# A change to a kernel

A Trainium2 kernel in raw Bass. Each change is traced through the code before it is run; then its result is given, and at the end why.

## The inputs

From the reference program:

~~~python
D_MODEL = 1024
BATCH = 1
SEQ = 512
DEPTH = 2
HEAD_DIM = 64
BLOCK = 128
A_HEADS = 8
A_KV = 2
WINDOW = 128
B_HEADS = 8
B_KV = 2
GRID_W = 64
C_WIDTH = 512
C_GROUPS = 4
C_GROUP_DIM = C_WIDTH // C_GROUPS
CHUNK = 128
N_BRANCH = 3
BRANCH_WIDTH = 512
ROPE_THETA = 10000.0
MEM_LEN = 256
X_HEADS = 4
X_HEAD_DIM = 128
X_WIDTH = X_HEADS * X_HEAD_DIM
D_FF = 2816
CONV_W = 3
ALPHA = (2 * DEPTH) ** 0.25
BETA = (8 * DEPTH) ** -0.25
LN_EPS = 1e-5
RMS_EPS = 1e-6
A_Q_W = A_HEADS * HEAD_DIM
A_KV_W = A_KV * HEAD_DIM
B_Q_W = B_HEADS * HEAD_DIM
B_KV_W = B_KV * HEAD_DIM
IN_SIZES = (A_Q_W, A_KV_W, A_KV_W, B_Q_W, B_KV_W, B_KV_W, 2 * C_WIDTH, N_BRANCH * D_MODEL)
D_IN = sum(IN_SIZES)
N_EVEN = (DEPTH + 1) // 2
N_ODD = DEPTH // 2
EPS = 1e-6
A_HEADS_2 = 4
A_WIDTH = D_MODEL // 2
HEAD_DIM_2 = A_WIDTH // A_HEADS_2
IDX_HEADS = 16
IDX_DIM = 64
TOPK_MAX = 256
Q_BLOCK = 128
ROPE_THETA_2 = 500000.0
POOL_WINDOWS = (2, 4, 8, 16)
B_WIDTH = D_MODEL - A_WIDTH
IN_AB = sum(AB_SIZES)
def setup_inputs(seed=0):
    out = dict(first_inputs(seed))
    for name, value in second_inputs(seed + 1).items():
        if name != "x":
            out[name + "_2"] = value
    return out
def setup_inputs(seed=0):
    import zlib
    import numpy as np
    out = dict(_drawn_inputs(seed))
    spreads = {}
    factors = {'b_gate': 3.674,
     'a_sink': 8.0,
     'b_q_gain': 8.0,
     'b_k_gain': 8.0,
     'c_ln_g': 7.98,
     'c_ln_b': 7.997,
     'c_bs': 8.0,
     'f_conv_b': 4.037,
     'norm_cross_2': 8.0,
     'norm_mem_2': 5.796,
     'a_q_norm_2': 8.0,
     'a_k_norm_2': 8.0,
     'conv_b_in_2': 5.536,
     'conv_dw_b_2': 3.269,
     'conv_ln_b_2': 6.31,
     'cross_q_norm_2': 8.0,
     'cross_k_norm_2': 8.0}
    for name, (base, spread) in spreads.items():
        noise = np.random.default_rng([zlib.crc32(name.encode()), seed]).standard_normal(out[name].shape)
        drawn = base * np.exp(spread * noise) if base else spread * noise
        out[name] = __import__('jax').numpy.asarray(drawn.astype(out[name].dtype))
    for name, factor in factors.items():
        out[name] = (out[name] * factor).astype(out[name].dtype)
    return out
~~~

## The kernel

This version passes the check below. Parts that the changes do not touch are left out, as marked.

~~~python
import numpy as np
import concourse.bass as bass
from concourse import mybir
from contextlib import ExitStack
F32 = mybir.dt.float32
F32R = mybir.dt.float32r
ALU = mybir.AluOpType
ACT = mybir.ActivationFunctionType
AX = mybir.AxisListType
S = 512
D = 1024
NT = 4
# ... lines 13 to 37 left out
MIXER2, CONVMOD = 6, 9
NRAW = 3
NR = 5
LOOK = 4
HEAD = 4
TAIL = 3
LEAD = 1
LEADT = 1
NU = 14480
PEC = (3, 4, 5, 6, 7)
SHIFTS = 9
SEMS = (
    "mm", "pe_at", "w_hi", "x_hi", "act_ev", "w_lo", "x_lo", "dve_ev", "pool_ev",
    "d_w0", "d_w1", "d_w2", "d_xt0", "d_xt1", "d_xt2", "d_xt3",
    "d_xt4", "d_xt5", "d_xt6", "d_xt7", "d_par", "d_cst", "d_gain0", "d_gain1", "d_sink",
    "d_gb0", "d_gb1", "d_lg", "d_lb", "d_bs", "d_ws", "d_mem", "d_row0", "d_row1", "d_pw", "d_band",
    "d_back0", "d_back1", "d_back2", "d_back3", "d_park0", "d_park1", "d_park2", "d_park3",
    "d_hs", "d_ph0", "d_ph1", "d_ys", "d_yb", "d_tz0", "d_tz1", "d_tz2", "d_tz3",
    "d_sw0", "d_sw1", "d_sw2",
    "d_out0", "d_out1", "d_out2", "d_out3", "d_out4", "d_out5", "d_out6", "d_out7",
)
class Events:
    def __init__(self, known, handles):
        self.known, self.handles = known, handles
        self.at, self.n = {}, dict.fromkeys(SEMS, 0)
    def up(self, sem, *names, by=1):
        self.n[sem] += by
        for name in names:
            assert name not in self.at, name
            self.at[name] = (sem, self.n[sem])
        return self.handles[sem], by
    def __getitem__(self, name):
# ... lines 70 to 78 left out
    def wait_ge(self, handle, value):
        if value and self.seen.get(str(handle), 0) < value:
            self.seen[str(handle)] = value
            if self.e is not DRY:
                self.e.wait_ge(handle, value)
# ... lines 84 to 107 left out
class Seven:
    def __init__(self, si, ph, pairs):
        self.si, self.ph, self.pairs = si, ph, tuple(pairs)
# ... lines 111 to 123 left out
def drive(*gens):
    live = [[g, r] for g, r in gens]
    while live:
        for item in list(live):
            for _ in range(item[1]):
                try:
                    next(item[0])
# ... lines 131 to 133 left out
def together(*gens):
    live = list(gens)
    while live:
        for g in list(live):
            try:
                next(g)
# ... lines 140 to 142 left out
def beside(main, *others):
    for _ in main:
        for g, r in others:
            for _ in range(r):
                next(g, None)
def chain(*fs):
    for f in fs:
        yield from f()
class Script:
    def __init__(self, plan):
# ... lines 153 to 162 left out
        self.raws = [j for j, d in enumerate(self.units) if d[0] != "seven"]
        self.raw = {j: r for r, j in enumerate(self.raws)}
    def add(self, *item):
        self.items.append(item)
    def take(self):
        b, before = self.free.pop(0)
# ... lines 169 to 173 left out
    def prefetch(self, i):
# ... lines 175 to 177 left out
        while self.split < min(i + 1 + LOOK, self.rel + NR, len(units)):
            if units[self.split][0] == "seven":
                _, F, q, c = units[self.split]
# ... lines 181 to 192 left out
    def gemm(self, G, evac, head=False, tail=None, fine=False):
        G.grp = [self.take() for _ in range(G.nout)]
        outs = list(range(G.nout))
        steps, q = [], min(HEAD, G.nu)
        if head:
            groups = [((0,), (0, 1)), ((1,), (2, 3))] if G.orient == "F" else [((t,), (t,)) for t in range(NT)]
            for n, (part, tiles) in enumerate(groups):
# ... lines 200 to 220 left out
        last = {s[0]: j for j, s in enumerate(steps)}
        for j, s in enumerate(steps):
# ... lines 223 to 228 left out
            if s[0] == "held":
                while self.held:
# ... lines 231 to 238 left out
            if ks[-1] == G.nk - 1 and part in (None, 1) and tail is None:
                for o in os_:
                    evac(o)
# ... lines 242 to 245 left out
    def ev(self, G):
        def evac(o):
            self.add("ev", G, o)
            self.give(G.grp[o])
        return evac
    def step_rest(self, n=1):
        for _ in range(n):
            if self.rest:
# ... lines 254 to 258 left out
                elif kind == "ln":
# ... lines 260 to 262 left out
    def rests(self):
        while self.rest:
# ... lines 265 to 268 left out
    def turn_upto(self, t):
        while any(kind == "turn" and tt <= t for kind, _, tt in self.rest):
# ... lines 271 to 282 left out
    def norm(self, si, t):
        if si <= 5:
            self.add("ln", si, t)
        if si >= 5:
            self.add("rms", si, t)
    def residual(self, si, name, idx, nk, op, norm=True, first=True, base=0):
        for hf in range(2):
            pieces = ((name, idx, hf * 512, hf * 512 + 512),)
            G = Gemm(si, "res", (hf, first, norm), nk, pieces, op, "T", 4, base=base)
            if not (norm and hf == 1):
                yield from self.gemm(G, self.ev(G))
                continue
            if si == 11:
                for t in range(NT):
                    self.add("store", 0, t)
                def last(t):
                    self.add("ev", G, t)
                    self.give(G.grp[t])
                    self.add("store", 1, t)
                yield from self.gemm(G, None, tail=last)
                continue
            self.last_res = G
            def tail(t):
# ... lines 306 to 310 left out
                else:
                    late = [("ln", si, 2), ("turn", si, 2), ("norm", si, 3)] if si in (2, 5) else \
                        [("ln", si, 2), ("norm", si, 3), ("turn", si, 2)]
                    self.rest = [("turn", si, 1)] + late + [("turn", si, 3)]
            yield from self.gemm(G, None, tail=tail)
# ... lines 316 to 335 left out
    def last_pairs(self, si, name, l):
# ... lines 337 to 351 left out
        def finish(t):
            if si == 11:
                for hf, G in enumerate(halves):
                    self.add("ev", G, t)
                    self.give(G.grp[t])
                    self.add("store", hf, t)
# ... lines 358 to 368 left out
        for t in range(2):
            part(t, 1)
            finish(t)
# ... lines 372 to 408 left out
    def attend(self, A, put, hold=False):
        n = len(A.items)
        grp, later, no = {}, [], 0
# ... lines 412 to 463 left out
    def mixer1(self, l):
# ... lines 465 to 483 left out
        def projB():
# ... lines 485 to 488 left out
            yield from self.gemm(G, self.ev(G), fine=True)
            G = Gemm(si, "v", l, 8, (("w_in", l, 2048, 2560),), "x", "T", 4)
            yield from self.gemm(G, self.ev(G), fine=True)
            while "sg" not in flag:
                yield
            for mgp in range(2):
                yield from gate(0, mgp)
            while "mg" not in flag:
                yield
            for mgp in range(2):
                yield from merge(0, mgp)
            for mgp in range(2):
                yield from gate(1, mgp)
        def last():
            for mgp in range(2):
                yield from merge(1, mgp, False)
            for mgp in range(2):
                yield from gate(2, mgp, False)
                for step, _ in enumerate(merge(2, mgp, False)):
# ... lines 508 to 516 left out
        def proA():
            for t in range(NT):
                self.add("rope", l, "A", t)
                yield
                turn("A", t)
        def proB():
            while "gotB" not in flag or "u" not in flag:
                yield
            for n in range(NT + 3):
                if 2 <= n <= NT + 1:
                    self.add("rope", l, "B", n - 2)
                if 1 <= n <= NT:
                    self.add("head_scale", l, n - 1)
                if n < NT:
                    self.add("head_norm", l, n)
# ... lines 532 to 536 left out
        def chunks():
            for t in range(NT):
                self.add("chunk_ln", l, t)
# ... lines 540 to 554 left out
        for _ in range(len(AA.items)):
            for steps in (first, normed, pb):
                next(steps, None)
        for _ in range(6):
            for steps in (first, second, pb):
                next(steps, None)
        flag.add("mg")
        for n, _ in enumerate(second):
            if n % 3 < 2:
                next(pb, None)
# ... lines 565 to 572 left out
    def cross1(self, l):
        si = 3 * l + CROSS
        self.add("gb_loads", si)
        G = Gemm(si, "xk", l, 8, (("x_wkv", l, 0, 512),), "mem", "F", 4, width=256)
        self.step_rest()
        for _ in self.gemm(G, self.ev(G)):
            self.step_rest()
        G = Gemm(si, "xv", l, 8, (("x_wkv", l, 512, 1024),), "mem", "T", 2)
        for _ in self.gemm(G, self.ev(G)):
# ... lines 582 to 587 left out
    def ffn(self, si, l):
# ... lines 589 to 591 left out
        up, down = ("f_w_up", "f_w_down") if one else (None, "ffn_w_down_2")
# ... lines 593 to 600 left out
        def made(pair, seven=None, per=(0, 0, 0, 0), loads={}):
            for step, _ in enumerate(ups(2 * pair)):
                if step in loads:
                    self.add("down_load", *loads[step], l)
# ... lines 605 to 609 left out
                for _ in range(per[step] if seven else 0):
                    next(seven, None)
# ... lines 612 to 614 left out
        F = [Seven(si, ph, range(3 * ph, 3 * ph + 3)) for ph in range(3)]
# ... lines 616 to 618 left out
        for ph in range(2):
            products, pair = self.seven(F[ph]), 3 * ph + 3
            made(pair, products, (0, 4, 4, 2))
            made(pair + 1, products, (2, 2, 0, 0), {n + 2: (F[ph + 1], F[ph], pair + n) for n in range(2)})
            made(pair + 2, loads={0: (F[ph + 1], F[ph], pair + 2)})
# ... lines 624 to 626 left out
        for _ in products:
            if self.soon:
                self.add(*self.soon.pop(0))
        while self.soon:
            self.add(*self.soon.pop(0))
        drive((self.last_pairs(si, down, l), 1))
    def mixer2(self):
# ... lines 634 to 637 left out
        def part(kind, tag, c0, c1, orient="T", nout=4, head=False, count=None):
# ... lines 639 to 641 left out
            def evac(o):
# ... lines 643 to 645 left out
            return self.gemm(G, evac, head=head)
        def queries(cg):
            for t in range(NT):
                while n_iq[cg] <= t:
# ... lines 650 to 659 left out
        def keys():
            while not n_ik[0]:
                yield
            for kind in ("ik_back", "ik_turn"):
# ... lines 664 to 666 left out
                for _ in range(3):
                    yield
        def scores(cg):
            while cg not in turned:
# ... lines 671 to 687 left out
        def choose():
            for group in ((1,), (2, 3)):
                while any(t not in scored for t in group):
# ... lines 691 to 698 left out
        def project():
            for which in range(2):
                yield from part("mq", which, which * 512, which * 512 + 512, count=n_q)
            yield from part("mu", 0, 1536, 2048, count=n_u)
            while 0 not in pro:
                yield
            yield from part("mv", 0, 1024, 1536)
        def turns():
            while len(scored) < NT:
                yield
            steps = [(which, t) for which in range(2) for t in range(NT)]
            for n in range(len(steps) + 4):
                if n < len(steps):
                    while n_q[steps[n][0]] < NT:
# ... lines 713 to 724 left out
        def pools():
            while n_u[0] < NT:
# ... lines 727 to 743 left out
        for _ in products:
            for steps, n in ((side, 3 if 0 in turned and len(scored) < NT else 2), (chooser, 7 if len(pro) == 2 else 3), (pool, 1)):
                for _ in range(n):
                    next(steps, None)
        beside(side, (chooser, 2))
        A = Att(("M", 0), si, 4, 128, 512, lambda t: (0, t + 1))
        def gated():
            steps = self.attend(A, self.put(A))
            for t, _ in A.items:
                while t not in picked:
                    yield
                yield next(steps)
            yield from steps
        drive((gated(), 1), (pool, 1), (chooser, 2))
        self.resid2(si, "w_out_ab_2", 0, "m2", True)
    def resid2(self, si, name, idx, op, mem):
        for n, _ in enumerate(self.residual(si, name, idx, 8, op)):
            if mem and n == 0:
                self.add("mem2_load", si + 1)
            if mem and n == 4:
                self.add("mem2_split", si + 1)
                self.add("mem2_low", si + 1)
    def convmod(self):
        si = CONVMOD
        gain = ("n_mix", 8)
        ready = set()
        def proj():
            for m in (0, 2, 4, 6):
# ... lines 772 to 775 left out
                def evac(o, m=m, ev=ev):
                    ev(o)
                    if o >= 2:
                        ready.add(m + o - 2)
                yield from self.gemm(G, evac, head=m == 0)
            self.last_cin = G
        def convs():
            for pair in ((0, 1), (2,)):
                while any(m not in ready for m in pair):
                    yield
                if 7 in ready:
# ... lines 787 to 789 left out
                for j in range(30):
                    self.add("conv", pair, j)
                    n += len(pair)
                    if n >= (4 if 7 not in ready else 6):
                        n = 0
                        yield
            self.add("conv_join", 2)
        def on_pe():
            while 0 not in ready:
                yield
            self.add("mem2_load", si + 1)
            self.add("tz_load", 0)
            yield
            yield
            self.add("mem2_split", si + 1)
# ... lines 805 to 832 stand in the diff
        self.add("conv_start")
        drive((proj(), 1), (convs(), 1), (on_pe(), 1))
        later = []
        self.add("c2_loads", 1)
        ahead = self.cross2_raw(1, 0, True, later)
        def fill(n):
            for _ in range(n):
                next(ahead, None)
        self.add("conv_mean", self.conv_g, 2, False, False)
        self.add("conv_mean", self.conv_g, 6, False, False)
        fill(2)
# ... lines 844 to 870 left out
        for evac in later:
            evac()
        self.resid2(si, "conv_w_out_2", 0, "conv", False)
    def cross2_raw(self, l, j, fine=False, later=None):
        si = 6 + 3 * l + CROSS
        name, op, n, gain = (("cross_wk_2", "mem", 2, "n_mem") if j < 2 else ("cross_wq_2", "x", 4, "n_cross"))
        G = Gemm(si, "craw", (l, j), 8, ((name, l, j % 2 * 512, j % 2 * 512 + 512),), op, "T", n, gain=(gain, l * 8))
        ev = self.ev(G)
        def evac(o):
            ev(o)
            self.got[l, j] = o + 1
        return self.gemm(G, evac if later is None else lambda o: later.append(lambda: evac(o)), fine=fine)
    def cross2(self, l):
        si = 6 + 3 * l + CROSS
        gm = ("n_mem", l * 8)
        if l == 0:
            self.add("c2_loads", l)
        def keys(j):
            for t in range(2):
                while self.got[l, j] <= t:
                    yield
                self.add("c_norm", l, j, t)
            for _ in range(3):
# ... lines 894 to 897 left out
        def queries(j):
            for t in range(NT):
                while self.got[l, j] <= t:
# ... lines 901 to 907 left out
        def values(cg):
            G = Gemm(si, "cval", (l, cg), 8, (("cross_wv_2", l, cg * 512, cg * 512 + 512),), "mem", "T", 2, gain=gm)
            return self.gemm(G, self.ev(G))
        def memory():
            if l == 0:
                yield from self.cross2_raw(l, 0)
            yield from self.cross2_raw(l, 1)
            yield from values(0)
        both = chain(lambda: keys(0), lambda: keys(1))
        beside(memory(), (both, 1), (self.rests(), 1))
        self.turn_upto(NT)
        drive((self.cross2_raw(l, 2), 1), (both, 1))
        drive((self.cross2_raw(l, 3), 1), (queries(2), 1))
        drive((values(1), 1), (queries(3), 1))
        A = Att(("C", l), si, 4, 256, 256, lambda t: (0, 2), group=2)
# ... lines 923 to 929 stand in the diff
        self.parked = nc.dram_tensor("park", (S, D), F32, kind="Internal").ap()
        self.hs = nc.dram_tensor("phase_in", (len(PEC), 128, S), F32, kind="Internal").ap()
        self.ys = nc.dram_tensor("phase_out", (len(PEC), 128, S), F32, kind="Internal").ap()
        sb = lambda n, s, d=F32: ctx.enter_context(nc.sbuf_tensor(n, s, d))
        self.x = sb("x", [128, NT, D])
        self.xh, self.xl = sb("xh", [128, 8, S], F32R), sb("xl", [128, 8, S], F32R)
        self.ah, self.al = sb("ah", [128, 12, S], F32R), sb("al", [128, 12, S], F32R)
        self.wr = sb("wr", [128, NRAW, 1024])
        self.wh, self.wl = sb("wh", [128, NR, 1024], F32R), sb("wl", [128, NR, 1024], F32R)
        self.gb = sb("gb", [128, 2, D])
        self.cst, self.par = sb("cst", [128, NCST]), sb("par", [128, NPAR])
# ... lines 941 to 997 left out
        self.hT = u(0, 3 * 542).rearrange("p (k s) -> p k s", k=3)
        self.hP = [u(1626 + 512 * q, 512) for q in range(len(PEC))]
        self.ph = [u(12016 + 544 * q, 544).rearrange("p (g t) -> p g t", g=4) for q in range(2)]
        self.halo = u(12016, 1088).rearrange("p (g t) -> p g t", g=8)[:, :, 0:8]
        self.yst = [u(13104 + 512 * q, 512) for q in range(2)]
# ... lines 1003 to 1047 left out
    def mraw(self, si):
        return self.mraws2[si == CONVMOD + 1]
# ... lines 1050 to 1078 left out
def rope_views(m, br, t):
# ... lines 1080 to 1083 left out
    src, dst = v(m.qk3[br][:, t, :]), v(m.ro[br][t % 2])
    tmp = [m.tmp[br][:, q * 320:(q + 1) * 320].rearrange("p (h g f) -> p h g f", h=10, g=g) for q in range(4)]
    cos, sin = bc(m.c("cos" + br)[:, t * 32:t * 32 + 32]), bc(m.c("sin" + br)[:, t * 32:t * 32 + 32])
    return src[:, :, :, 0, :], src[:, :, :, 1, :], dst[:, :, :, 0, :], dst[:, :, :, 1, :], tmp, cos, sin
def tensor_program(m, sc, ev, pe):
# ... lines 1089 to 1095 left out
    def mm(G, u, outs, part, fin):
# ... lines 1097 to 1102 left out
        for o in outs:
# ... lines 1104 to 1108 left out
            for kk, k in enumerate(G.ks(u)):
                xh, xl, kb = m.xh, m.xl, k
                if G.op == "x":
                    if G.si == 0:
                        pe.wait_ge(*ev["xt", k])
                    else:
                        for t in tiles:
                            pe.wait_ge(*ev["xs", G.si, t, k // 4 * 4])
                elif G.op == "mg":
                    pe.wait_ge(*ev["merged", G.si, k])
                elif G.op == "mem":
                    pe.wait_ge(*ev["mem", G.si])
# ... lines 1121 to 1151 left out
                for q, (lw, rw) in enumerate(seq):
# ... lines 1153 to 1160 left out
    def smm(F, q, c):
        j = F.slot[q, c]
        pe.wait_ge(*ev["w_lo", j])
        for tt in range(2):
# ... lines 1165 to 1168 left out
            if q in AFTER:
                pe.wait_ge(*ev["sev", F.si, F.ph, AFTER[q], tt])
            for kk, pair in enumerate(F.chunks[c]):
# ... lines 1172 to 1176 left out
                for n, (lw, rw) in enumerate(((hh, wh), (hh, wl), (hl, wh))):
                    i = pe.e.matmul(ps[:, :], lw, rw, start=g not in opened, stop=whole and n == 2, skip_group_check=True)
                    opened.add(g)
            names = [("grp7", F.si, F.ph, q, tt)] if whole else []
# ... lines 1181 to 1184 left out
    def turn_x(si, t, j, g):
        ps = begin(g)
        pe.wait_ge(*ev["d_cst"])
        src = m.slot(si, t) if si >= 6 else m.x[:, t, :]
        pe.wait_ge(*ev["xn" if si >= 6 else "ln", si, t])
        for q in range(4):
            i = pe.e.transpose(ps[:, tile(q)], src[:, tile(j + q)], ident)
        i.then_inc(*ev.up("pe_at", ("grp", g), ("turned", si, t, j)))
    def qk_turn(l, br, t, part, g):
        ps = begin(g)
        pe.wait_ge(*ev["d_cst"])
        src = m.kd[br][t % 2] if part else m.ro[br][t % 2]
# ... lines 1197 to 1202 left out
        for q in range(n):
            i = pe.e.transpose(ps[:, tile(q)], src[:, tile(q)], ident)
        i.then_inc(*ev.up("pe_at", ("grp", g), ("qk_turned", l, br, t, part)))
    def qk(A, i, g):
# ... lines 1207 to 1231 left out
        for q, (lw, rw) in enumerate(pairs):
            ins = pe.e.matmul(ps[:, 0:w], lw, rw, start=q == 0, stop=q == len(pairs) - 1)
        ins.then_inc(*ev.up("pe_at", ("grp", g)))
    def pt(A, i, g):
# ... lines 1236 to 1238 left out
        src = m.pbuf(A, i)
        n = src.shape[-1] // 128
        for q in range(n):
            ins = pe.e.transpose(ps[:, tile(q)], src[:, tile(q)], ident)
        ins.then_inc(*ev.up("pe_at", ("grp", g), ("p_turned", A.name, i)))
    def pv(A, i, g):
# ... lines 1245 to 1251 left out
        src = m.ptbuf(A, i)
# ... lines 1253 to 1268 left out
    def oput(A, t, c, no, g):
# ... lines 1270 to 1272 left out
        src = m.obuf(A, no)
# ... lines 1274 to 1276 left out
    def chunk(l, c, g):
        ps = begin(g)
        pe.wait_ge(*ev["d_ws", l])
        for n in range(NT):
            pe.wait_ge(*ev["chunk_ln", l, n])
# ... lines 1282 to 1318 left out
    def pool_sum(c, g):
        ps = begin(g)
        pe.wait_ge(*ev["d_band"])
        for t in range(NT):
            pe.wait_ge(*ev["mu", t])
            src = m.mut[:, t, tile(c)]
# ... lines 1325 to 1336 left out
    def conv_pe(ch, q, g, bank):
        if g == 0:
            begin(bank)
            pe.wait_ge(*ev["phase_in", ch])
# ... lines 1341 to 1345 left out
        i.then_inc(*ev.up("pe_at", ("tz_used", n), *([("grp", bank), ("phase_used", q)] if g == 3 else [])))
    def conv_mean(g, ch, start, stop):
# ... lines 1348 to 1350 left out
        pe.wait_ge(*ev["conv_y", ch])
# ... lines 1352 to 1356 left out
        for ch in range(8):
# ... lines 1358 to 1379 left out
    does = dict(mm=mm, smm=smm, turn_x=turn_x, qk_turn=qk_turn, qk=qk, pt=pt, pv=pv, oput=oput, chunk=chunk, iq_turn=iq_turn,
# ... lines 1381 to 1385 left out
def scalar_program(m, sc, ev, act):
# ... lines 1387 to 1395 left out
    def split_seven(j):
        _, F, q, c = sc.units[j]
# ... lines 1398 to 1439 left out
    def rms(si, t):
        ss, rs = m.st[:, 240 + t:241 + t], m.st[:, 244 + t:245 + t]
        if si == 5:
            act.wait_ge(*ev["ln", si, t])
# ... lines 1444 to 1465 left out
    def mem2_split(si):
# ... lines 1467 to 1473 left out
    def head_norm(l, t):
# ... lines 1475 to 1526 left out
    def evac(G, o):
# ... lines 1528 to 1596 left out
        elif G.kind == "cin" and o < 2:
# ... lines 1598 to 1600 left out
            if m0 >= 4:
                act.wait_ge(*ev["hT", m0 - 4 + o])
            act.e.activation(m.th[(m0 + o) % 4], ps[:, :], ACT.Tanh, bias=m.hbc[:, m0 + o:m0 + o + 1], scale=0.5) \
                .then_inc(*ev.up("act_ev", done, ("th", m0 + o)))
        elif G.kind == "craw":
# ... lines 1606 to 1613 left out
            src = ps[:, :] if on_act or j < 2 else m.craw(l, j)[:, o, :]
# ... lines 1615 to 1666 left out
    def conv_pe_ev(ch, q, bank):
        ps = psum(bank)
        if q >= 2:
            act.wait_ge(*ev["d_ys", q - 2])
# ... lines 1671 to 1673 left out
        i.then_inc(*ev.up("act_ev", ("free", bank), ("conv_ps", ch)))
    def conv_var(g):
        for ch in range(8):
# ... lines 1677 to 1692 left out
    does = dict(xt=xt, split=split, hid_hi=hid_hi, turn_x=turn_x, rms=rms, merged=merged, mem_load=mem_load, mem2_split=mem2_split,
                head_norm=head_norm, qk_turn=qk_turn, qk=qk, pt=pt, on=on, oput=oput, chunk=chunk, ev=evac,
# ... lines 1695 to 1699 left out
def vector_program(m, sc, ev, dve):
# ... lines 1701 to 1714 left out
    def split_seven(j):
        _, F, q, c = sc.units[j]
# ... lines 1717 to 1757 left out
    def sev(F, q, tt):
        ps = bk[sc.bank[F.home[HOME[q]][tt]]]
        dve.wait_ge(*ev["grp7", F.si, F.ph, q, tt])
# ... lines 1761 to 1763 left out
        for n, (half, hf) in enumerate(PART[q]):
            t = 2 * half + tt
            xs = m.x[:, t, hf * 512:hf * 512 + 512]
# ... lines 1767 to 1791 left out
    def turn_x(si, t, j, g):
        ps = bk[sc.bank[g]]
        dve.wait_ge(*ev["xs_hi", si, t, j])
        dve.e.tensor_tensor(m.xl[:, j:j + 4, tile(t)], four(ps), m.xh[:, j:j + 4, tile(t)].bitcast(F32), ALU.subtract) \
            .then_inc(*ev.up("x_lo", ("free", g), ("xs", si + 1, t, j)))
    def ln(si, t):
# ... lines 1798 to 1809 left out
        dve.e.scalar_tensor_tensor(x, x, rs, m.gb[:, 1, :], ALU.mult, ALU.add) \
            .then_inc(*ev.up("dve_ev", ("ln", si, t)))
# ... lines 1812 to 1815 left out
    def mem_split(si):
        dve.wait_ge(*ev["mem_hi", si])
        dve.e.tensor_tensor(m.meml, m.mraw(si).rearrange("p (k s) -> p k s", k=8), m.memh.bitcast(F32), ALU.subtract) \
            .then_inc(*ev.up("x_lo", ("mem", si)))
# ... lines 1820 to 1822 left out
    def head_norm(l, t):
# ... lines 1824 to 1826 left out
    def head_scale(l, t):
# ... lines 1828 to 1831 left out
    def rope(l, br, t):
        x1, x2, d1, _, tmp, cos, sin = rope_views(m, br, t)
# ... lines 1834 to 1926 left out
    def chunk_ln(l, t):
# ... lines 1928 to 1939 left out
        dve.e.scalar_tensor_tensor(x, x, rs, m.lb, ALU.mult, ALU.add).then_inc(*ev.up("dve_ev", ("chunk_ln", l, t)))
# ... lines 1941 to 1954 left out
    def evac(G, o):
        g = G.grp[o]
        done = ("free", g)
        if G.kind == "res":
            hf, first, norm = G.tag
            xs = m.x[:, o, hf * 512:hf * 512 + 512]
# ... lines 1961 to 1968 left out
            else:
                dve.e.tensor_tensor(xs, xs, ps[:, :], ALU.add).then_inc(*ev.up("dve_ev", done, name))
            if G.si < 6 and norm and hf == 0:
                own()
                dve.e.bn_stats(m.st[:, o * 16:o * 16 + 6], xs).then_inc(*ev.up("dve_ev"))
# ... lines 1974 to 2026 left out
        elif G.kind == "cin":
# ... lines 2028 to 2032 left out
            else:
                ps = psum(g)
                dve.wait_ge(*ev["th_half", f])
                if f < 3:
                    i = dve.e.scalar_tensor_tensor(m.hT[:, f, 30:542], ps[:, :], m.p("cv_bin", f, 1), th, ALU.add, ALU.mult)
                else:
                    i = dve.e.scalar_tensor_tensor(m.in_time(m.hP[f - 3]), m.by_four(ps[:, :]), m.p("cv_bin", f, 1),
                                                   m.by_four(th), ALU.add, ALU.mult)
                i.then_inc(*ev.up("dve_ev", done, ("hT", f)))
# ... lines 2042 to 2063 left out
    def rope_in_place(src, nh, half, cs, t, scratch, *names):
        cos = m.c("cos" + cs)[:, t * half:t * half + half].unsqueeze(1).broadcast_to([128, nh, half])
        sin = m.c("sin" + cs)[:, t * half:t * half + half].unsqueeze(1).broadcast_to([128, nh, half])
        v, n = heads(src, nh), nh * half
# ... lines 2068 to 2141 left out
    def conv_start():
# ... lines 2143 to 2145 left out
        dve.e.memset(m.hT[:, :, 0:30], 0.0).then_inc(*ev.up("dve_ev", "conv_zero"))
    def conv0(pair):
        dve.wait_ge(*ev["conv_zero"])
        for ch in pair:
            dve.wait_ge(*ev["hT", ch])
            dve.e.tensor_scalar(m.cacc[ch], m.hT[:, ch, 30:542], m.p("dw_w", ch * 31 + 30, 1), m.p("dw_b", ch, 1),
                                ALU.mult, ALU.add).then_inc(*ev.up("dve_ev", ("conv_at", ch, 0)))
        if len(pair) == 1:
            dve.e.tensor_scalar(m.ysum, m.hT[:, ch, 0:512], m.p("dw_w", ch * 31, 1), None, ALU.mult) \
                .then_inc(*ev.up("dve_ev", ("conv_at", ch, 1)))
    def conv(pair, j):
        if len(pair) == 1 and j == 0:
            return
        for ch in pair:
# ... lines 2160 to 2162 left out
            names = [at, ("conv_y", ch)] if j == 29 and len(pair) == 2 else [at]
            taps, w = m.hT[:, ch, j:j + 512], m.p("dw_w", ch * 31 + j, 1)
# ... lines 2165 to 2169 left out
    def conv_join(ch):
        own()
        dve.e.tensor_tensor(m.in_time(m.y[:, ch, :]), m.by_four(m.cacc[ch]), m.by_four(m.ysum), ALU.add) \
            .then_inc(*ev.up("dve_ev", ("conv_y", ch)))
# ... lines 2174 to 2178 left out
        for ch in range(8):
# ... lines 2180 to 2210 left out
    does = dict(xt=xt, split=split, comb=comb, hid_lo=hid_lo, combo=combo, sev=sev, turn_x=turn_x, ln=ln, merged=merged, mem_load=mem_split, mem2_low=mem_split,
                gate_bias=gate_bias, head_norm=head_norm, head_scale=head_scale, rope=rope, qk_turn=qk_turn, qk=qk, pt=pt, on=on, oput=oput,
                chunk_ln=chunk_ln, chunk=chunk, ev=evac, iq_rope=iq_rope, iq_turn=iq_turn, ik_back=ik_back,
# ... lines 2214 to 2217 left out
    for kind, *args in sc.items:
        if kind in does:
            does[kind](*args)
def gpsimd_program(m, sc, ev, pool):
# ... lines 2222 to 2230 left out
    def ln(si, t):
# ... lines 2232 to 2234 left out
    def rms(si, t):
        pool.wait_ge(*ev["ss", si, t])
        rstd(m.st[:, 244 + t:245 + t], m.st[:, 240 + t:241 + t], 1.0 / D, RMS_EPS, ("rs", si, t))
    def head_norm(l, t):
# ... lines 2239 to 2241 left out
    def head_scale(l, t):
# ... lines 2243 to 2250 left out
    def rope(l, br, t):
        x1, x2, _, d2, tmp, cos, sin = rope_views(m, br, t)
# ... lines 2253 to 2271 left out
    def chunk_ln(l, t):
# ... lines 2273 to 2275 left out
    def evac(G, o):
# ... lines 2277 to 2285 left out
        ch = mgp * 4 + o
# ... lines 2287 to 2290 left out
    def mem2_split(si):
        if si == CONVMOD + 1:
            return
        for t in range(2):
            pool.wait_ge(*ev["mss", si, t])
        rstd(m.mrs, m.mrs, 1.0 / D, RMS_EPS, ("mrs", si))
    def mq_norm(which, t):
        ss = m.mrow(which, t)
        pool.wait_ge(*ev["mq_sq", which, t])
        rstd(ss, ss, 1.0 / 128, RMS_EPS, ("mq_rs", which, t))
    def mq_scale(which, t):
        v = heads(m.mraws[which][:, t, :], 4)
        pool.wait_ge(*ev["mq_scaled", which, t])
# ... lines 2304 to 2314 stand in the diff
            does[kind](*args)
def sync_program(m, sc, ev, sp):
    ins = m.ins
    def weights(r):
        if r < len(sc.raws):
            _, nk, pieces, _ = sc.units[sc.raws[r]]
            n = nk * sum(p[3] - p[2] for p in pieces)
            sp.e.dma_start(m.wr[:, r % NRAW, 0:n], ins["wpk"][r, :, 0:n]) \
                .then_inc(*ev.up(f"d_w{r % NRAW}", ("d_w", sc.raws[r]), by=16))
    def down_load(F, before, pair, l):
        n = F.pairs.index(pair)
# ... lines 2326 to 2329 left out
        sp.e.dma_start(m.wd[:, n].rearrange("p b c -> p (b c)"), ins["wdn"][(F.si // 6 * 2 + l) * 9 + pair, :, :]) \
            .then_inc(*ev.up(f"d_sw{n}", ("d_sw", F.si, pair), by=16))
    def start():
        for q in range(8):
            sp.e.dma_start(m.u(q * 512, 512), ins["xT"][:, q * 512:q * 512 + 512]) \
                .then_inc(*ev.up(f"d_xt{q}", ("d_xt", q), by=16))
            if q < NRAW:
                weights(q)
        sp.e.dma_start(m.cst[:, :], ins["cst"]).then_inc(*ev.up("d_cst", "d_cst", by=16))
        sp.e.dma_start(m.par[:, :], ins["par"]).then_inc(*ev.up("d_par", "d_par", by=16))
# ... lines 2340 to 2345 left out
    def mix_loads(l):
        if l:
            sp.wait_ge(*ev["merge", l - 1, 2, 1, 3])
        sp.e.dma_start(m.gq, row("b_q_gain", l, 64)).then_inc(*ev.up("d_gain0", ("d_gain", ("B", l), 0), by=16))
        sp.e.dma_start(m.gk, row("b_k_gain", l, 64)).then_inc(*ev.up("d_gain1", ("d_gain", ("B", l), 1), by=16))
        sp.e.dma_start(m.sink, row("a_sink", l, 8)).then_inc(*ev.up("d_sink", ("d_sink", l), by=16))
    def park(l):
        if l:
            for t in range(NT):
                sp.wait_ge(*ev["ln", 3 * l - 1, t])
                sp.e.dma_start(m.parked[tile(t), :], m.x[:, t, :]).then_inc(*ev.up(f"d_park{t}", ("d_park", l, t), by=16))
    def gb_rows(si):
        l, n = si // 3, si % 3 + 1
        sp.e.dma_start(m.gb[:, 0, :], row(f"ln{n}_g", l, D)).then_inc(*ev.up("d_gb0", ("d_gb", si, 0), by=16))
        sp.e.dma_start(m.gb[:, 1, :], row(f"ln{n}_b", l, D)).then_inc(*ev.up("d_gb1", ("d_gb", si, 1), by=16))
    def chunk_loads(l):
        sp.wait_ge(*ev["qk_turned", l, "B", 3, 1])
        sp.wait_ge(*ev["o_turned", ("B", l), 3])
        sp.e.dma_start(m.lg, row("c_ln_g", l, 512)).then_inc(*ev.up("d_lg", ("d_lg", l), by=16))
        sp.e.dma_start(m.lb, row("c_ln_b", l, 512)).then_inc(*ev.up("d_lb", ("d_lb", l), by=16))
        sp.e.dma_start(m.bs, row("c_bs", l, 512)).then_inc(*ev.up("d_bs", ("d_bs", l), by=16))
        sp.e.dma_start(m.wsT, ins["wsT"][l, :, :]).then_inc(*ev.up("d_ws", ("d_ws", l), by=16))
        sp.wait_ge(*ev["pv", ("B", l), 31])
        gb_rows(3 * l)
    def gb_loads(si):
        sp.wait_ge(*ev["ln", si - 1, 3])
        gb_rows(si)
    def mem_load(si):
        sp.wait_ge(*ev["merge", si // 3, 2, 1, 3])
        sp.e.dma_start(m.mraw(si), ins["memT"]).then_inc(*ev.up("d_mem", ("d_mem", si), by=16))
    def back(l):
        sp.wait_ge(*ev["merged", 3 * l, 7])
        src = m.parked if l else ins["x"]
        for t in range(NT):
            if l:
                sp.wait_ge(*ev["d_park", l, t])
            sp.e.dma_start(m.x[:, t, :], src[tile(t), :]).then_inc(*ev.up(f"d_back{t}", ("d_back", l, t), by=16))
    def m2_loads():
        sp.wait_ge(*ev["xs", 6, 3, 4])
        sp.e.dma_start(m.mgain[0], row("a_q_norm_2", 0, 128)).then_inc(*ev.up("d_gain0", ("d_gain", ("M", 0), 0), by=16))
        sp.e.dma_start(m.mgain[1], row("a_k_norm_2", 0, 128)).then_inc(*ev.up("d_gain1", ("d_gain", ("M", 0), 1), by=16))
    def pool_loads():
        sp.wait_ge(*ev["causal", 3])
        sp.e.dma_start(m.pband, ins["pband"]).then_inc(*ev.up("d_band", "d_band", by=16))
        sp.e.dma_start(m.pw_, ins["pool_w_2"]).then_inc(*ev.up("d_pw", "d_pw", by=16))
    def mem2_load(si):
        if si == MIXER2 + 1:
            sp.wait_ge(*ev["pv", ("M", 0), 15])
        else:
            sp.wait_ge(*ev["xs", CONVMOD, 3, 4])
        sp.e.dma_start(m.mraw(si), ins["mem_2T"]).then_inc(*ev.up("d_mem", ("d_mem", si), by=16))
# ... lines 2397 to 2428 stand in the diff
        else:
            sp.wait_ge(*ev["mem", CONVMOD + 1])
            sp.wait_ge(*ev["d_ys", 4])
        sp.e.dma_start(m.cgain[0], row("cross_q_norm_2", l, 256)).then_inc(*ev.up("d_gain0", ("d_gain", ("C", l), 0), by=16))
        sp.e.dma_start(m.cgain[1], row("cross_k_norm_2", l, 256)).then_inc(*ev.up("d_gain1", ("d_gain", ("C", l), 1), by=16))
    def store(hf, t):
        a = slice(hf * 512, hf * 512 + 512)
        sp.wait_ge(*ev["res", 11, hf, t])
        sp.e.dma_start(m.out[tile(t), a], m.x[:, t, a]).then_inc(*ev.up(f"d_out{hf * 4 + t}", ("d_out", hf, t), by=16))
    def finish():
        for t in range(NT):
            sp.wait_ge(*ev["d_park", 1, t])
            for hf in range(2):
                sp.wait_ge(*ev["d_out", hf, t])
# ... lines 2443 to 2449 stand in the diff
def emit(nc, ins, out, sc):
    with ExitStack() as ctx:
        m = Mem(nc, ctx, ins, out)
        programs = [tensor_program, vector_program, scalar_program, gpsimd_program, sync_program]
        ev = Events(None, dict.fromkeys(SEMS))
        for f in programs:
            f(m, sc, ev, Engine(DRY))
        ev = Events(ev.at, {name: ctx.enter_context(nc.semaphore(name)) for name in SEMS})
        block = ctx.enter_context(nc.Block())
        @block.tensor
        def _(eng):
            tensor_program(m, sc, ev, Engine(eng))
        @block.vector
        def _(eng):
            vector_program(m, sc, ev, Engine(eng))
        @block.scalar
        def _(eng):
            scalar_program(m, sc, ev, Engine(eng))
        @block.gpsimd
        def _(eng):
            gpsimd_program(m, sc, ev, Engine(eng))
        @block.sync
        def _(eng):
# ... lines 2473 to 2499 left out
def bands():
    b = np.zeros((128, 4, 272), np.float32)
    j, t = np.arange(128)[:, None], np.arange(128)[None, :]
    for c, w in enumerate(POOL_W):
# ... lines 2504 to 2511 left out
def lay_out(inputs, plan):
# ... lines 2513 to 2520 left out
    a["memT"] = feature_major(g["mem"][0])
# ... lines 2522 to 2557 left out
    for j, (k0, nk, pieces, _) in enumerate(plan):
# ... lines 2559 to 2577 left out
def kernel(**inputs):
    import concourse.bacc as _bacc
    from concourse import mybir as _mybir
    from concourse.bass_utils import run_bass_kernel_spmd as _run
# ... lines 2582 to 2584 left out
    ins = {k: nc.dram_tensor("in_" + k, v.shape, _mybir.dt.float32, kind="ExternalInput").ap()
# ... lines 2586 to 2590 left out
~~~

## The check

Each version is built for the chip and then run in the instruction-level simulator with its race detector on. The run must end, and the outputs must be finite and agree with the reference within bounds. A version can fail by a data race, a semaphore race, a deadlock, NaN or inf, wrong values, a read of memory that it has not written, or a refusal by the build. The simulator fills memory that was never written with NaN and refuses most reads of bytes that still belong to an earlier tile.

## Change 1, to the kernel above

~~~diff
--- before.py
+++ after.py
@@ -805,28 +805,42 @@
             self.add("mem2_low", si + 1)
             yield
             self.add("tz_load", 1)
-            for q, m in enumerate(PEC):
-                while m not in ready:
-                    yield
-                self.add("phase_put", m, q)
-                yield
-                if q < 2:
-                    self.add("phase_get", m, q)
-            self.add("tz_load", 2)
-            self.add("tz_load", 3)
-            for q, m in enumerate(PEC):
+            def block(q, m):
                 bank = self.take()
                 for g in range(4):
+                    n = 4 * q + g
                     self.add("conv_pe", m, q, g, bank)
-                    if 0 < 4 * q + g < 4 * len(PEC) - 3:
-                        self.add("tz_load", 4 * q + g + 3)
-                    if g % 2:
+                    later = n + 2 if n < 2 else n + 3
+                    if n != 2 and later < 4 * len(PEC):
+                        self.add("tz_load", later)
+                    if q == 0 or g % 2:
                         yield
                 self.add("conv_pe_ev", m, q, bank)
                 self.give(bank)
                 if q + 2 < len(PEC):
                     self.add("phase_get", PEC[q + 2], q + 2)
                 self.add("phase_out", m, q)
+            while 3 not in ready:
+                yield
+            self.add("phase_put", 3, 0)
+            self.add("phase_get", 3, 0)
+            for _ in range(4):
+                yield
+            early = block(0, 3)
+            for q, m in enumerate(PEC):
+                while m not in ready:
+                    next(early, None)
+                    yield
+                if q:
+                    self.add("phase_put", m, q)
+                if q == 1:
+                    self.add("phase_get", m, q)
+            yield from early
+            self.add("tz_load", 4)
+            self.add("tz_load", 5)
+            for q, m in enumerate(PEC):
+                if q:
+                    yield from block(q, m)
             self.conv_g = self.take()
             for n, ch in enumerate((0, 1, 3, 4, 5)):
                 self.add("conv_mean", self.conv_g, ch, n == 0, False)
@@ -923,7 +937,7 @@
         drive((self.attend(A, self.put(A), True), 1))
         self.resid2(si, "cross_wo_2", l, "att2", False)
 def tz_at(n):
-    return 1 + (n - 1) % 3 if n else 0
+    return n % 2 if n < 4 else (2, 3, 1)[(n - 4) % 3]
 class Mem:
     def __init__(self, nc, ctx, ins, out):
         self.ins, self.out = ins, out
@@ -2304,11 +2318,34 @@
         pool.wait_ge(*ev["d_gain", ("M", 0), which])
         pool.e.tensor_tensor(v, v, m.mgain[which].unsqueeze(1).broadcast_to([128, 4, 128]), ALU.mult) \
             .then_inc(*ev.up("pool_ev", ("mq_gain", which, t)))
+    def phase_put(ch, q):
+        pool.wait_ge(*ev["hT", ch])
+        pool.e.dma_start(m.hs[q, :, :], m.hP[q]).then_inc(*ev.up("d_hs", ("d_hs", q), by=16))
+    def phase_get(ch, q):
+        pool.wait_ge(*ev["d_hs", q])
+        pool.wait_ge(*ev["conv_zero"])
+        if q >= 2:
+            pool.wait_ge(*ev["phase_used", q - 2])
+        src = m.hs[q, :, :].rearrange("(g c) (p t) -> p c g t", g=4, p=4)
+        for p in range(4):
+            pool.e.dma_start(m.ph[q % 2][32 * p:32 * p + 32, :, 8:136], src[p]) \
+                .then_inc(*ev.up(f"d_ph{q % 2}", *([("phase_in", ch)] if p == 3 else []), by=16))
+    def phase_out(ch, q):
+        pool.wait_ge(*ev["conv_ps", ch])
+        pool.e.dma_start(m.ys[q, :, :], m.yst[q % 2]).then_inc(*ev.up("d_ys", ("d_ys", q), by=16))
+        pool.wait_ge(*ev["d_ys", q])
+        if ch in (6, 7):
+            pool.wait_ge(*ev["conv_y", ch - 6])
+        src = m.ys[q, :, :].rearrange("(p c) (g t) -> g c p t", g=4, p=4)
+        for g in range(4):
+            pool.e.dma_start(m.y[32 * g:32 * g + 32, ch, :].rearrange("c (p t) -> c p t", p=4), src[g]) \
+                .then_inc(*ev.up("d_yb", *([("conv_y", ch)] if g == 3 else []), by=16))
     def conv_col(g):
         pool.wait_ge(*ev["conv_cols"])
         pool.e.tensor_tensor(m.ctot[:, 0:4], m.ctot[:, 0:4], m.c("pw")[:, 0:4], ALU.pow) \
             .then_inc(*ev.up("pool_ev", "conv_root"))
-    does = dict(ln=ln, rms=rms, head_norm=head_norm, head_scale=head_scale, rope=rope, chunk_ln=chunk_ln, ev=evac, mem2_split=mem2_split,
+    does = dict(phase_put=phase_put, phase_get=phase_get, phase_out=phase_out,
+                ln=ln, rms=rms, head_norm=head_norm, head_scale=head_scale, rope=rope, chunk_ln=chunk_ln, ev=evac, mem2_split=mem2_split,
                 mq_norm=mq_norm, mq_scale=mq_scale, conv_col=conv_col)
     for kind, *args in sc.items:
         if kind in does:
@@ -2397,32 +2434,10 @@
         for t in range(2 if si == MIXER2 + 1 else 0):
             sp.e.dma_start(m.mrows[t], ins["mem_2"][tile(t), :]).then_inc(*ev.up(f"d_row{t}", ("d_row", si, t), by=16))
     def tz_load(n):
-        sp.wait_ge(*ev[("xs", CONVMOD, 3, 4) if n == 0 else ("mem", CONVMOD + 1) if n == 1 else ("hT", 7) if n < 4 else
-                       ("tz_used", n - 3)])
+        sp.wait_ge(*ev[("xs", CONVMOD, 3, 4) if n == 0 else ("mem", CONVMOD + 1) if n == 1 else ("tz_used", n - 2) if n < 4 else
+                       ("hT", 7) if n < 6 else ("tz_used", n - 3)])
         b = tz_at(n)
         sp.e.dma_start(m.tz[b], ins["tz"][n, :, :]).then_inc(*ev.up(f"d_tz{b}", ("d_tz", n), by=16))
-    def phase_put(ch, q):
-        sp.wait_ge(*ev["hT", ch])
-        sp.e.dma_start(m.hs[q, :, :], m.hP[q]).then_inc(*ev.up("d_hs", ("d_hs", q), by=16))
-    def phase_get(ch, q):
-        sp.wait_ge(*ev["d_hs", q])
-        sp.wait_ge(*ev["conv_zero"])
-        if q >= 2:
-            sp.wait_ge(*ev["phase_used", q - 2])
-        src = m.hs[q, :, :].rearrange("(g c) (p t) -> p c g t", g=4, p=4)
-        for p in range(4):
-            sp.e.dma_start(m.ph[q % 2][32 * p:32 * p + 32, :, 8:136], src[p]) \
-                .then_inc(*ev.up(f"d_ph{q % 2}", *([("phase_in", ch)] if p == 3 else []), by=16))
-    def phase_out(ch, q):
-        sp.wait_ge(*ev["conv_ps", ch])
-        sp.e.dma_start(m.ys[q, :, :], m.yst[q % 2]).then_inc(*ev.up("d_ys", ("d_ys", q), by=16))
-        sp.wait_ge(*ev["d_ys", q])
-        if ch in (6, 7):
-            sp.wait_ge(*ev["conv_y", ch - 6])
-        src = m.ys[q, :, :].rearrange("(p c) (g t) -> g c p t", g=4, p=4)
-        for g in range(4):
-            sp.e.dma_start(m.y[32 * g:32 * g + 32, ch, :].rearrange("c (p t) -> c p t", p=4), src[g]) \
-                .then_inc(*ev.up("d_yb", *([("conv_y", ch)] if g == 3 else []), by=16))
     def c2_loads(l):
         if l == 0:
             sp.wait_ge(*ev["o_turned", ("M", 0), 3])
@@ -2443,7 +2458,7 @@
         sp.e.nop()
     does = dict(start=start, split=split, mix_loads=mix_loads, park=park, chunk_loads=chunk_loads, gb_loads=gb_loads,
                 mem_load=mem_load, back=back, m2_loads=m2_loads, pool_loads=pool_loads, mem2_load=mem2_load,
-                c2_loads=c2_loads, tz_load=tz_load, phase_put=phase_put, phase_get=phase_get, phase_out=phase_out, store=store, down_load=down_load, finish=finish)
+                c2_loads=c2_loads, tz_load=tz_load, store=store, down_load=down_load, finish=finish)
     for kind, *args in sc.items:
         if kind in does:
             does[kind](*args)
~~~

### Trace

1. The diff, in order.
 - Script `on_pe`: the loop of `conv_pe`, tz loads, `phase_get` and `phase_out` becomes a generator `block(q, m)`. `early = block(0, 3)` advances inside the wait loop. tz loads 2 and 3 now come from inside the first block, 4 and 5 after it.
 - `tz_at`: the mapping onto slots 0 to 3 changes, and so `d_tz0..3`.
 - `phase_put`, `phase_get` and `phase_out` move to the gpsimd program. They touch `hs`, `ys`, `ph`, `yst`, `y`, `d_hs`, `d_ph*`, `d_ys`, `d_yb`.
 - `tz_load` waits change.
 - The sync `does` table loses three names and the pool table gains them.

2. tz slots. `n % 2 if n < 4 else (2, 3, 1)[(n - 4) % 3]` gives n=0..9 the slots 0,1,0,1,2,3,1,2,3,1, and 19 gives slot 2 plus (15%3=0), that is 2. Waits: n=2 takes `tz_used` 0 (slot 0), n=3 takes `tz_used` 1 (slot 1), n=4 and 5 take `hT` 7, n=6 takes `tz_used` 3 (slot 1's last user), n=7 takes `tz_used` 4, n=19 takes `tz_used` 16 (12%3=0, slot 2). Each overwrite follows the last read of its own slot. Slots 2 and 3 keep the `hT` 7 wait they had.

3. Is every tz loaded exactly once? n=0 adds 2, n=1 adds 3, n=2 adds none, n=3 adds 6, n=4 adds 7, n=16 adds 19, and n=17 gives 20, which is refused. Loads 4 and 5 are explicit and 0 and 1 come earlier. All 20 are present. On slot 1 the issue order is 1, 3, 6, 9, matching the count; 6 precedes 4 and 5 but uses another semaphore. No `d_tz` semaphore has two loads in flight, since each reload waits for a use that followed the earlier load.

4. Can `phase_get(5, 2)`, at the end of `early`, reach the pool queue before `phase_put(5, 2)`? That would hang, since pool would wait for `d_hs` 2 ahead of the DMA that raises it. The rounds must be counted. A unit holds 1024 columns; the `cin` gemms for m=4 and m=6 are 8 k of 512 columns, so 4 units and 4 steps. The residual agrees: `n == 4` there marks the start of its second half. Let channels 2 and 3 become ready in round R. `proj` runs before `on_pe` in each round.
 - Round R: put 0, get 0, first yield. The other yields end R+1, R+2 and R+3.
 - Round R+4: `proj` has finished m=4, so 4 and 5 are ready. Put 1, get 1 and put 2 are added; channel 6 is missing, so `early` takes its first step.
 - R+5, R+6, R+7: steps two, three and four.
 - R+8: 6 and 7 are ready; puts 3 and 4 are added, then `yield from early` adds the evacuation, `phase_get(5, 2)` and `phase_out(3, 0)`.
 So put 2 precedes get 2. The step generator's yields are partly left out, but the four-step count leaves several rounds of slack before the fifth `next`.

5. Waiting between PE and the others. `conv_pe` 0 waits for `phase_in` 3, which needs `hT` 3, `d_hs` 0 and `conv_zero`. All derive from work emitted before R+4. `tz_load` 2 holds the sync queue until `tz_used` 0; PE reaches it after the R+4 step, whose weights were prefetched earlier on sync. `tz_load` 6 holds it until `tz_used` 3, emitted at R+7, before the R+8 step. `tz_load` 1 waits for `mem`, split at R-2. No cycle appears.

6. Pool queue order: put 0, get 0, put 1, get 1, puts 2, 3, 4, get 2, out 0, and so on. Get 2 waits for `phase_used` 0, from `conv_pe` 3. Out 3 and out 4 wait for `conv_y` 0 and 1; the printed `conv` code on DVE waits on nothing pool does later. `conv_col` is added after all blocks and waits for statistics that need them. `mem2_split` returns at once for this stage. No cycle.

7. Semaphore counts. `d_hs` is raised only by pool now, as are `d_ph*`, `d_ys` and `d_yb`, so the dry run numbers them consistently. Can the wait for `d_hs` 2 (48) be met by puts 3 or 4 in flight? The Trainium skill (DMA: Bandwidth & Descriptors) warns of shared semaphores in flight. By the silicon rule the exposure is real. In this order put 2 and both later puts were also ahead of get 2 before the change, from one sync queue; now it is one pool queue. What differs is software against hardware descriptor generation, and no printed line makes the checker treat them apart. It remains a small risk. `d_ph` is waited at the full four-DMA total.

8. Legality. The moved DMAs are fp32 DRAM to SBUF or back, without transpose or cast, with PSUM nowhere. The same skill page allows plain DMAs from gpsimd. Dim 0 steps single partitions in `ph[32p:32p+32]` and `y[32g:32g+32]`. Legal.

9. Waits lost by sync. `c2_loads(1)` no longer follows sync's own wait for `conv_y` 1 or the gets; it has `("mem", CONVMOD + 1)` and `d_ys` 4. `d_ys` 4 implies `conv_ps` 7 and every phase use through pool's order. Where `cgain` lies is left out.

10. Ordering lost by earlier tz loads. Formerly n=2 needed `hT` 7, so `conv_pe_ev` for block 0 came after DVE had read every `th`. Now block 0 can finish earlier. `phase_out(3, 0)` stands behind put 4 on pool, whose `hT` 7 wait covers the write of `y`. The ACT write of `yst[0]`, at 13104, has no such wait. Whether `th` overlaps it is left out. Slots 2 and 3, the ones guarded by `hT` 7, still keep it. Slot 0 is finished at n=2, before `conv_ps` 3, so anything laid over it after block 0 stays ordered.

11. PSUM. `early` takes one bank after m=4 has returned its four; m=6 takes four others. `conv_pe` fills a bank of its own over four steps, so interleaved `mm` groups cannot clear its bits. `begin(bank)` at g=0 is unchanged.

12. Weighing. The riskiest new access is get 2, which would hang if emitted before put 2; the four yields and the four-step gemm close it. The remaining doubts are the earlier `yst[0]` write and pool's shared `d_hs`, both unproved. The forecast is a pass.

Verdict before the run: it passes the check (chance of passing: 77 in 100).

### Result

The version failed with a semaphore race.

~~~text
SemaphoreRace: Pool (I-30129) waits for semaphore $144 d_hs >= 48, which can be met by Pool (I-30123) (incremented it to 48) and also by Pool (I-30127) (incremented it to 80): on hardware the wait may pass after either.
~~~

## Trying a fix

Step 7 found it: I-30129 is get 2 waiting for `d_hs` 48, I-30123 put 2, and I-30127 put 4 reaching 80. Each put needs its own count. `d_yb` is shared too: successive `phase_out` calls do not wait on `d_yb` for earlier `y` copies, so each channel gets its own count as a precaution.

~~~diff
--- before.py
+++ after.py
@@ -53,5 +53,6 @@
     "d_gb0", "d_gb1", "d_lg", "d_lb", "d_bs", "d_ws", "d_mem", "d_row0", "d_row1", "d_pw", "d_band",
     "d_back0", "d_back1", "d_back2", "d_back3", "d_park0", "d_park1", "d_park2", "d_park3",
-    "d_hs", "d_ph0", "d_ph1", "d_ys", "d_yb", "d_tz0", "d_tz1", "d_tz2", "d_tz3",
+    "d_hs0", "d_hs1", "d_hs2", "d_hs3", "d_hs4", "d_ph0", "d_ph1", "d_ys",
+    "d_yb0", "d_yb1", "d_yb2", "d_yb3", "d_yb4", "d_tz0", "d_tz1", "d_tz2", "d_tz3",
     "d_sw0", "d_sw1", "d_sw2",
     "d_out0", "d_out1", "d_out2", "d_out3", "d_out4", "d_out5", "d_out6", "d_out7",
@@ -2321,5 +2322,5 @@
     def phase_put(ch, q):
         pool.wait_ge(*ev["hT", ch])
-        pool.e.dma_start(m.hs[q, :, :], m.hP[q]).then_inc(*ev.up("d_hs", ("d_hs", q), by=16))
+        pool.e.dma_start(m.hs[q, :, :], m.hP[q]).then_inc(*ev.up(f"d_hs{q}", ("d_hs", q), by=16))
     def phase_get(ch, q):
         pool.wait_ge(*ev["d_hs", q])
@@ -2340,5 +2341,5 @@
         for g in range(4):
             pool.e.dma_start(m.y[32 * g:32 * g + 32, ch, :].rearrange("c (p t) -> c p t", p=4), src[g]) \
-                .then_inc(*ev.up("d_yb", *([("conv_y", ch)] if g == 3 else []), by=16))
+                .then_inc(*ev.up(f"d_yb{q}", *([("conv_y", ch)] if g == 3 else []), by=16))
     def conv_col(g):
         pool.wait_ge(*ev["conv_cols"])
~~~

Get 2 now waits for 16 on `d_hs2`, which only put 2 raises, and each `conv_y` from a copy waits for 64 on a semaphore that only its four copies raise. Eight semaphores are added, making 72 in `SEMS`, below the 256 on the core, of which some are reserved. The doubts are the earlier `yst[0]` write and the waits that `c2_loads(1)` lost on sync; both rest on left-out layouts, and either could be a second fault. Chance of passing: 76 in 100.

The patched version passed the check.

The pass confirms that separate counts for the five puts remove the reported race. Not every put needed one: get 0 and get 1 wait on pool for puts 0 and 1 before the next put is issued, so only the count of put 2 had to be told apart from those of puts 3 and 4. The patch cures the fault and adds no wait, so the change stays whole; it costs eight more semaphores. The `d_yb` hunk ran only together with the others, so its need is not proven by a run. The doubts about `yst[0]` and `c2_loads(1)` rested on left-out layouts, and no fault showed there. The patched version was not run on a chip.

## Why change 1 failed

An uncounted increment is safe when it is ordered after the wait or after the increments that the wait counted. Put 4's is ordered after neither: it is issued ahead of get 2's wait, no completion wait separates puts 2 to 4, and on a chip nothing is ordered across engines.

On sync the same order passed for another reason: before the change `tz_load` 5, ahead of get 2, waited for `tz_used` 2, the use of a load issued behind put 4 on the same queue; pool awaits no DMA issued behind put 4 before get 2. The Trainium skill (DMA: Bandwidth & Descriptors) grants SP no FIFO completion.

The trace in hindsight. Step 7 is the wrong one. It asked the right question, cited the rule that answers it, then closed with "no printed line makes the checker treat them apart" and called it "a small risk". It assumed that moving DMAs from `sp.e.dma_start` to `pool.e.dma_start` leaves the check's view of their order unchanged. Step 4 had already shown puts 2, 3 and 4 ahead of get 2, so the increments of puts 3 and 4 were not ordered after its wait.

Step 7 also passed `d_yb` with "the dry run numbers them consistently". Consistent numbering alone does not keep the next block's copies from filling the 64 that stands for `conv_y` 3; here each `phase_out` first waits for its own `ys` store, issued behind the earlier copies on the same queue. The message does not name `d_yb`. Step 12 then let the pass forecast stand with the shared `d_hs` "unproved".

To carry over. Where several DMAs raise one semaphore, and again when they move to another queue, list for every wait the DMAs that it does not count. If the waiting engine does not already know that the increment of one has landed, and it is ordered neither after the wait nor after the increments that the wait counted, treat it as a race, even if the same order passed from SP.
